# Two-layer transformer: mixed attention, mixture of experts, gated convolutional feed-forward

A Trainium2 kernel in Tile, and a series of changes to it. Each change is traced through the code, then its result is given.

The kernel keeps the activations of 256 tokens transposed in `XT` and runs attention, a mixture of experts, a second mixer and a convolutional feed-forward over them for each layer. The tensor engine accumulates into PSUM banks of pool `ps`, the scalar and vector engines evacuate them, and weights stream by DMA into tiles of 8 KiB per partition. In `moe`, twelve passes (STATIC, then PASSES) gather token rows, run gate, up and down products and scatter the result; `ring_order` deals the weight tiles to the loads, and `tc.If` blocks over REST take the tokens beyond an expert's capacity. Scratch tiles from `tmp` share slots by size: 385 to 1024 bytes go to tag t1k with T1 slots, larger ones to t2k with T2. The waits for data follow from the tile accesses, and a slot is released after the last access to its tile.

## The inputs

The reference program's inputs, by name, type and shape:

~~~text
x: float32 [1, 256, 1024]
c: float32 [1, 1024]
positions: int32 [1, 256]
ada_w: float32 [2, 1024, 6144]
ada_b: float32 [2, 6144]
norm_g: float32 [2, 2, 1024]
final_g: float32 [1024]
diff_w_in: float32 [1, 1024, 3072]
diff_w_out: float32 [1, 1024, 1024]
diff_lambda: float32 [1, 4, 64]
diff_subln_g: float32 [1, 128]
nsa_w_in: float32 [1, 1024, 1840]
nsa_w_out: float32 [1, 1024, 1024]
nsa_cmp_pos: float32 [1, 2, 32, 64]
nsa_cmp_w1: float32 [1, 2, 2048, 256]
nsa_cmp_b1: float32 [1, 2, 256]
nsa_cmp_w2: float32 [1, 2, 256, 64]
moe_w_group: float32 [2, 1024, 4]
moe_b_group: float32 [2, 4]
moe_w_expert: float32 [2, 4, 1024, 8]
moe_b_expert: float32 [2, 4, 8]
moe_w_gate: float32 [2, 32, 1024, 256]
moe_w_up: float32 [2, 32, 1024, 256]
moe_w_down: float32 [2, 32, 256, 1024]
w_in_2: float32 [2, 1024, 2308]
b_forget_2: float32 [2, 4]
sgu_ln_g_2: float32 [2, 256]
sgu_ln_b_2: float32 [2, 256]
sgu_w_2: float32 [2, 4, 128, 128]
sgu_b_2: float32 [2, 4, 128]
pool_w_2: float32 [2, 4, 64, 64]
pool_scale_2: float32 [2, 256]
w_o_2: float32 [2, 1024, 1024]
ln1_g_2: float32 [2, 1024]
ln1_b_2: float32 [2, 1024]
w_up_2: float32 [2, 1024, 5632]
conv_w_2: float32 [2, 3, 5632]
conv_b_2: float32 [2, 5632]
w_down_2: float32 [2, 2816, 1024]
ln2_g_2: float32 [2, 1024]
ln2_b_2: float32 [2, 1024]
~~~

## The kernel

This version passes the check below. Parts that the changes do not touch are left out, as marked.

~~~python
import math
from contextlib import ExitStack
import numpy as np
import concourse.bass as bass
import concourse.tile as tile
from concourse import mybir
F32 = mybir.dt.float32
F32R = mybir.dt.float32r
BF16 = mybir.dt.bfloat16
I32 = mybir.dt.int32
U32 = mybir.dt.uint32
AF = mybir.ActivationFunctionType
OP = mybir.AluOpType
AX = mybir.AxisListType
PSUM = bass.MemoryType.PSUM
S = 256
D = 1024
KT = D // 128
DEPTH = 2
NEG = -1e30
EPS = 1e-6
LN_EPS = 1e-5
ALPHA = (2 * DEPTH) ** 0.25
DFF = 2816
NE = 32
MAGIC = 12582912.0
RING, T1, T2 = 7, 9, 6
NSPLIT = 2
LG = 40
TAIL = 12
COND = 16
POOL_WINDOWS = (2, 4, 8, 16)
C_ID, C_NEG, C_UINC, C_CS, C_INVF, C_IOTA, C_CMPN, C_CMPM, C_BLK, C_LSEL, C_IB, C_KR, C_KC, C_EC, C_CAP, C_M8, C_G8, C_END = \
    np.cumsum([0, 128, 128, 128, 64, 8, 256, 32, 32, 8, 4, 64, 32, 64, 1, 32, 8, 240]).tolist()
VEC_ROWS = {}
_row = 0
for _name, _n in (("c", 8), ("ada_b0", 48), ("norm_g", 32), (None, 128),
                  ("ada_b1", 48), ("nsa_cmp_pos", 32), ("ln1_g_2", 16), ("ln1_b_2", 16), ("ln2_g_2", 16), (None, 256),
                  ("conv_b_2", 88), ("ln2_b_2", 16), ("final_g", 8), ("diff_subln_g", 1), ("nsa_cmp_b1", 4),
                  ("sgu_b_2", 8), (None, 384),
                  ("conv_w_2", 264), ("pool_scale_2", 4)):
    if _name is None:
        _row = _n
        continue
    VEC_ROWS[_name] = _row
    _row += _n
N_VEC = 6
NS = 4
ND = NE - NS
CAP = [128, 128, 96] + [64] * 4 + [32] * 21 + [64] * NS
def _heavy(r, s=0):
    return [(0, 128, r, s)]
def _pair(r, q, s=0):
    return [(0, 64, r, s), (64, 64, q, s)]
def _quad(rs, s=0):
    return [(32 * i, 32, r, s) for i, r in enumerate(rs)]
STATIC = [_pair(ND, ND + 1), _pair(ND + 2, ND + 3)]
PASSES = [_heavy(0), _quad(range(24, 28)), _quad(range(8, 12)), _heavy(1), _quad(range(12, 16)),
          _pair(3, 4), _quad(range(16, 20)), _pair(5, 6), [(0, 64, 2, 0), (64, 32, 2, 64), (96, 32, 7, 0)],
          _quad(range(20, 24))]
REST = [[_heavy(0, 128), _heavy(1, 128), [(0, 64, 2, 96), (64, 32, 2, 160)]],
        [_pair(3, 4, 64), [(0, 32, 5, 64), (32, 32, 6, 64), (64, 32, 7, 32), (96, 32, 8, 32)],
         _quad(range(9, 13), 32), _quad(range(13, 15), 32)],
        [x for e in range(ND, NE) for x in (_heavy(e, 64), [(0, 64, e, 192)])]]
REST_RANKS = [(0, 3), (3, 15), (ND, NE)]
def shape_constants():
    p = np.arange(128)
    cf = np.zeros((128, C_END), np.float32)
    cf[:, C_ID:C_ID + 128] = np.eye(128)
    cf[:, C_NEG:C_NEG + 128] = np.where(p[None, :] > p[:, None], np.float32(NEG), 0)
    cf[:, C_UINC:C_UINC + 128] = p[:, None] <= p[None, :]
    inv_freq = (np.float32(500000.0) ** (-np.arange(0, 16, 2, dtype=np.float32) / np.float32(16))).astype(np.float32)
    pos = np.arange(S, dtype=np.float32)
    ang = pos[:, None] * inv_freq[None, :]
    cos, sin = np.cos(ang).astype(np.float32), np.sin(ang).astype(np.float32)
# ... lines 76 to 105 left out
def emit(tc, A, out, dbg=None):
# ... lines 107 to 109 left out
    with ctx:
        cons = ctx.enter_context(tc.tile_pool(name="cons", bufs=1))
        wp = ctx.enter_context(tc.tile_pool(name="wp", bufs=RING))
        sp = ctx.enter_context(tc.tile_pool(name="sp", bufs=2))
        hp = ctx.enter_context(tc.tile_pool(name="hp", bufs=8))
        tp = ctx.enter_context(tc.tile_pool(name="tp", bufs=2))
        ps = ctx.enter_context(tc.tile_pool(name="ps", bufs=4, space=PSUM))
        def con(shape, name, dt=F32):
            return cons.tile(shape, dt, name=name, tag=name)
        def heap(shape, name, dt=F32):
            return hp.tile(shape, dt, name=name, tag="heap")
        def tmp(shape, name, dt=F32, bufs=None):
            n = int(np.prod(shape[1:])) * (2 if dt == BF16 else 4)
            if n > 1024:
                assert n <= 2048, (name, n)
                return tp.tile(shape, dt, name=name, tag="t2k", bufs=T2)
            if n > 384:
                return tp.tile(shape, dt, name=name, tag="t1k", bufs=T1)
            return tp.tile(shape, dt, name=name, tag=name, bufs=bufs or 2)
        def bank(shape, name, tag="ps", dt=F32):
            return ps.tile(shape, dt, name=name, tag=tag, bufs=4)
        act = nc.scalar.activation
        dve = nc.vector
        pool = nc.gpsimd
        mm = nc.tensor.matmul
        def copy(o, i, eng=0):
            if eng == 0:
                act(o, i, AF.Copy)
            else:
                dve.tensor_copy(o, i)
        vec = heap([128, N_VEC, 128], "vec")
        pool.memset(vec[:, 0, :], 0.0)
        pool.memset(vec[:, 1:, :], 0.0)
        cf = con([128, C_END], "cf")
        nc.sync.dma_start(cf, A["const_f"])
        xn = heap([128, 2, D], "xn")
        def vload(name, src):
            r0 = VEC_ROWS[name]
            n = src.shape[0]
            while n:
                t, r = divmod(r0, 128)
                m = min(n, 128 - r)
                nc.sync.dma_start(vec[r:r + m, t, :], src[src.shape[0] - n:src.shape[0] - n + m, :])
                r0 += m
                n -= m
# ... lines 155 to 158 left out
        def late_vectors():
            vload("final_g", A["final_g"].rearrange("(r q) -> r q", q=128))
            vload("diff_subln_g", A["diff_subln_g"])
            vload("nsa_cmp_b1", A["nsa_cmp_b1"].rearrange("l k (r q) -> (l k r) q", q=128))
            vload("sgu_b_2", A["sgu_b_2"].rearrange("l g q -> (l g) q"))
            vload("pool_scale_2", A["pool_scale_2"].rearrange("l (r q) -> (l r) q", q=128))
            vload("ada_b1", A["ada_b"][1].rearrange("(r q) -> r q", q=128))
            vload("nsa_cmp_pos", A["nsa_cmp_pos"].rearrange("l k (m j) d -> (l k m) (j d)", j=2))
            for nm in ("ln1_g_2", "ln1_b_2", "ln2_g_2", "ln2_b_2", "conv_b_2"):
                vload(nm, A[nm].rearrange("l (r q) -> (l r) q", q=128))
            vload("conv_w_2", A["conv_w_2"].rearrange("l w (r q) -> (l w r) q", q=128))
        ident = cf[:, C_ID:C_ID + 128]
        identb = con([128, 128], "identb", BF16)
        dve.tensor_copy(identb, ident)
        negb = con([128, 128], "negb", BF16)
        dve.tensor_copy(negb, cf[:, C_NEG:C_NEG + 128])
        uinc = cf[:, C_UINC:C_UINC + 128]
        ustrb = con([128, 128], "ustrb", BF16)
        dve.tensor_sub(ustrb, uinc, ident)
        onesb = con([128, 128], "onesb", BF16)
        dve.memset(onesb, 1.0)
        ones = con([128, 1], "ones")
        dve.memset(ones, 1.0)
        b32 = con([128, 64], "b32", BF16)
        dve.memset(b32, 32.0)
        keyb = con([1, 96], "keyb", BF16)
        dve.tensor_copy(keyb, cf[0:1, C_KR:C_KR + 96])
        mean1 = con([128, 1], "mean1")
        dve.memset(mean1, 1.0 / D)
        mean2 = con([128, 1], "mean2")
        dve.memset(mean2, 1.0 / 128)
        epsc = con([128, 2], "epsc")
        dve.memset(epsc[:, 0:1], EPS)
        dve.memset(epsc[:, 1:2], LN_EPS)
        vecT = con([128, N_VEC * 128], "vecT")
        def vector_columns(t):
            p = bank([128, 128], "pvec")
            nc.tensor.transpose(p, vec[:, t, :], ident)
            dve.tensor_copy(vecT[:, t * 128:(t + 1) * 128], p)
        def VC(name, off=0, n=1):
            c = VEC_ROWS[name] + off
            return vecT[:, c:c + n]
        XT = con([128, KT, S], "XT")
        for k2 in range(KT // 2):
            p = bank([128, 2, S], "pxt")
            for kk in range(2):
                for b in range(2):
                    k = 2 * k2 + kk
                    nc.tensor.transpose(p[:, kk, b * 128:(b + 1) * 128], xn[:, b, k * 128:(k + 1) * 128], ident)
            copy(XT[:, 2 * k2:2 * k2 + 2, :], p, k2 % 2)
        def wload(src, shape, name="w"):
            t = wp.tile(shape, F32, name=name, tag="w")
            nc.sync.dma_start(t, src)
            return t
        def split(w, shape):
            hi = sp.tile(shape, F32R, name="whi", tag="whi")
            lo = sp.tile(shape, F32R, name="wlo", tag="wlo")
            n = shape[1] // NSPLIT
            for i in range(NSPLIT):
                s = slice(i * n, i * n + n)
                act(hi[:, s, :], w[:, s, :], AF.Copy)
                dve.tensor_sub(lo[:, s, :], w[:, s, :], hi[:, s, :])
            return hi, lo
        def hilo(src, shape, name):
            hi = heap(shape, name + "h", F32R)
            lo = heap(shape, name + "l", F32R)
            return hi, lo
        def kp(w):
            return w.rearrange("(k p) f -> p k f", p=128)
        def mm3(o, ahi, alo, bhi, blo, start, stop):
            mm(o, alo, bhi, start=start, stop=False, skip_group_check=True)
            mm(o, ahi, blo, start=False, stop=False, skip_group_check=True)
            mm(o, ahi, bhi, start=False, stop=stop, skip_group_check=True)
# ... lines 232 to 249 left out
        def proj_T(hh, hl, chunk, evac, fill=None, korder=tuple(range(KT)), post=None):
# ... lines 251 to 265 left out
            if post:
                post(3)
        modT = [con([128, 6, KT], f"modT{i}") for i in range(DEPTH)]
        cR = con([128, KT, 32], "cR")
        def cond():
            ca = tmp([128, KT], "ca")
            act(ca, VC("c", 0, KT), AF.Silu)
            dve.tensor_copy(cR, ca[:, :, None].to_broadcast([128, KT, 32]))
        def ada(i, v):
            box = []
            def step(c):
# ... lines 277 to 289 left out
                p2 = bank([128, 2, 128], "padaT")
                for h in range(2):
                    nc.tensor.transpose(p2[:, h, :], row[:, h * 128:(h + 1) * 128], ident)
                o = modT[i][:, v, :].rearrange("p (i h) -> p i h", h=2)
                src = p2.rearrange("p h (i q) -> p i h q", q=32)[:, :, :, 0]
                bias = VC(f"ada_b{i}", v * KT, KT).rearrange("p (i h) -> p i h", h=2)
                dve.tensor_add(o, src, bias)
            return [lambda c=c: step(c) for c in range(4)]
        def preload(func, after):
            d = tmp([128, 1], "preload")
            act(d, after, func, scale=0.0, bias=epsc[:, 0:1])
        def sum_squares(p, sq, src, k2, start):
            act(sq[:, 2 * k2:2 * k2 + 2, :], src[:, 2 * k2:2 * k2 + 2, :], AF.Square)
            for k in (2 * k2, 2 * k2 + 1):
                for b in range(2):
                    mm(p[:, b:b + 1], sq[:, k, 128 * b:128 * b + 128], mean1,
                       start=(start and k == 0 and b == 0), stop=(k == KT - 1), skip_group_check=True)
        def rstd_cols(p, eps_col):
            sd = tmp([128, 2], "sd")
            act(sd, p, AF.Sqrt, bias=epsc[:, eps_col:eps_col + 1])
            rt = tmp([128, 2], "rt")
            dve.reciprocal(rt, sd)
            return rt
        def rstd_of(src, eps_col):
            sq = heap([128, KT, S], "sq")
            p = bank([128, 2], "pss")
            for k2 in range(KT // 2):
                sum_squares(p, sq, src, k2, True)
            rt = rstd_cols(p, eps_col)
            r = bank([128, S], "prs")
            for b in range(2):
                nc.tensor.transpose(r[:, b * 128:(b + 1) * 128], rt[:, b:b + 1].to_broadcast([128, 128]), ident)
            return r
        def affine(o, x, scale, bias, on_dve):
            if on_dve:
                dve.tensor_scalar(o, x, scale, bias, op0=OP.mult, op1=OP.add)
            else:
                act(o, x, AF.Identity, scale=scale, bias=bias)
        def mod_scale(i, which):
            a = tmp([128, KT], "nscale")
            dve.scalar_tensor_tensor(a, modT[i][:, 3 * which + 1, :], 1.0, VC("norm_g", (2 * i + which) * KT, KT),
                                     op0=OP.add, op1=OP.mult)
            return a
        def mod_norm(i):
            a = mod_scale(i, 0)
            sh = modT[i][:, 0, :]
            r = rstd_of(XT, 0)
            h = heap([128, KT, S], "h")
            hh, hl = hilo(None, [128, KT, S], "h")
            for k in range(KT):
                dve.scalar_tensor_tensor(h[:, k, :], XT[:, k, :], a[:, k:k + 1], r, op0=OP.mult, op1=OP.mult)
                act(hh[:, k, :], h[:, k, :], AF.Identity, bias=sh[:, k:k + 1])
                dve.scalar_tensor_tensor(hl[:, k, :], h[:, k, :], sh[:, k:k + 1], hh[:, k, :], op0=OP.add,
                                         op1=OP.subtract)
            return hh, hl
        def add_gated(gate):
            def evac(m, p):
                dve.scalar_tensor_tensor(XT[:, m, :], p, gate[:, m:m + 1], XT[:, m, :], op0=OP.mult, op1=OP.add)
            return evac
        def rope(v, heads, cos2, sin2, eng):
            t1 = tmp([128, 8, 16], "rot1")[:, :heads, :]
            t2 = tmp([128, 8, 16], "rot2")[:, :heads, :]
            eng.tensor_mul(t2[:, :, 0:8], v[:, :, 8:16], sin2[:, None, 0:8].to_broadcast([128, heads, 8]))
            eng.tensor_mul(t2[:, :, 8:16], v[:, :, 0:8], sin2[:, None, 8:16].to_broadcast([128, heads, 8]))
            eng.tensor_mul(t1, v[:, :, 0:16], cos2[:, None, :].to_broadcast([128, heads, 16]))
            eng.tensor_add(v[:, :, 0:16], t1, t2)
        cs1 = con([128, 2, 2, 16], "cs1")
        def rope_tables():
            pi = tmp([128, 2], "posi", I32)
# ... lines 359 to 387 left out
        def scores(qT, kz, tag):
            s1 = bank([128, 2, 256], "s1", tag)
            mm(s1, qT[:, 128:256], kz, start=True, stop=False, skip_group_check=True)
            s0 = bank([128, 2, 128], "s0", tag)
            mm(s0, qT[:, 0:128], kz[:, :, 0:128], start=True, stop=False, skip_group_check=True)
            return s0, s1
        def mask(s0, s1):
            nb = negb[:, None, :].to_broadcast([128, 2, 128])
            mm(s1[:, :, 128:256], identb, nb, start=False, stop=True, skip_group_check=True)
            mm(s0, identb, nb, start=False, stop=True, skip_group_check=True)
# ... lines 398 to 409 left out
        def scale_p(p0, p1, r):
            for c in range(2):
                pool.tensor_mul(p0[:, c, :], p0[:, c, :], r[:, 0, c:c + 1].to_broadcast([128, 128]))
                if c == 0:
                    dve.tensor_scalar(p1[:, c, :], p1[:, c, :], r[:, 1, c:c + 1], None, op0=OP.mult)
                else:
                    pool.tensor_mul(p1[:, c, :], p1[:, c, :], r[:, 1, c:c + 1].to_broadcast([128, 256]))
        def transpose_p(a0, a1, eng):
            p = bank([128, 384], "pat")
            nc.tensor.transpose(p[:, 0:128], a0, ident)
            nc.tensor.transpose(p[:, 128:256], a1[:, 0:128], ident)
            nc.tensor.transpose(p[:, 256:384], a1[:, 128:256], ident)
            o = tmp([128, 384], "at", bufs=4)
            copy(o, p, eng)
            return o
        def qk_transposes(view, n, dst, zero_pad):
            for j in range(0, n, 2):
                p = bank([128, 2, S], "ptr")
                for jj in range(2):
                    for b in range(2):
                        nc.tensor.transpose(p[:, jj, b * 128:(b + 1) * 128], view(j + jj, b), ident)
                if not zero_pad:
                    copy(dst[:, j:j + 2, :], p, (j // 2) % 2)
                else:
                    copy(dst(j)[0:64, :, 0, :], p[0:64], 0)
                    copy(dst(j)[64:128, :, 1, :], p[64:128], 1)
        def diff_attention(hh, hl, gate, fill, before_out):
            W = A["diff_w_in"][0]
# ... lines 438 to 441 left out
            lam = tmp([128, 4, 64], "lam")
            nc.sync.dma_start(lam, bass.AP(tensor=A["diff_lambda"].tensor, offset=A["diff_lambda"].offset,
                                      ap=[[0, 128], [64, 4], [1, 64]]))
            lt = tmp([128, 2, 64], "lamt")
# ... lines 446 to 453 left out
            def evac(b, c0, n, p):
                g = c0 // 512
                dst = (qn, kn, vn)[g // 2][:, b, (g % 2) * 512:(g % 2) * 512 + 512]
                act(dst, p, AF.Copy, scale=0.125 if g < 2 else 1.0)
                if g < 4:
                    rope(dst.rearrange("p (h d) -> p h d", d=64), 8, cs1[:, b, 0, :], cs1[:, b, 1, :], pool)
# ... lines 460 to 469 left out
            def head_scores(h):
                s0, s1 = scores(qT[:, h, :], kz[h // 4][:, h % 4, :, :], "acc")
                mask(s0, s1)
                p0, p1, r = softmax(s0, s1)
                dve.tensor_scalar(r[:, :, 1], r[:, :, 1], lamf, None, op0=OP.mult)
                for b, p in ((0, p0), (1, p1)):
                    n = 128 * b + 128
                    pool.tensor_mul(p[:, 1, :], p[:, 1, :], r[:, b, 1:2].to_broadcast([128, n]))
                    dve.scalar_tensor_tensor(p[:, 0, :], p[:, 0, :], r[:, b, 0:1], p[:, 1, :], op0=OP.mult,
                                             op1=OP.subtract)
                return p0, p1
# ... lines 481 to 522 left out
        def nsa_attention(hh, hl, gate, fill, before_out):
            W = A["nsa_w_in"][0]
            qn = heap([128, 2, 8, 2, 64], "nqn")
            kv = heap([128, 2, 816], "nkv")
            KZ = heap([128, 2, 2, S], "nkz")
            pool.memset(KZ, 0.0)
            XK = heap([128, 2, 1024], "ncx")
            X = XK[:, 0].rearrange("p (j m c) -> p j m c", j=2, m=16)
# ... lines 531 to 608 left out
            VP = heap([128, 1536], "nvp")
            VB = VP[:, 0:1024].rearrange("p (g h d) -> p g h d", g=2, h=8)
# ... lines 611 to 656 left out
            def head_scores(h, g):
                s0, s1 = scores(qT[:, h, :], KZ[:, g], "acc")
                mask(s0, s1)
                p0, p1, r = softmax(s0, s1)
                dve.tensor_mul(r, r, gt[:, :, g, h, 1:3])
                scale_p(p0, p1, r)
                return p0, p1
# ... lines 664 to 689 left out
            def chunk(j):
                w = wp.tile([128, KT, 256], F32, name="w", tag="w")
                for g in range(2):
                    nc.sync.dma_start(w[64 * g:64 * g + 64],
                                      A["nsa_w_out"][0, 512 * g:512 * g + 512, 256 * j:256 * j + 256]
                                      .rearrange("(h d) f -> d h f", d=64))
                return w
            proj_T(oh, ol, chunk, add_gated(gate), post=before_out())
        wr, br_ = {}, {}
        def router_loads(i):
            wr[i] = con([128, KT, LG], "wr")
            br_[i] = con([128, LG], "br")
            pool.memset(wr[i], 0.0)
            pool.memset(br_[i], -3e38)
            nc.sync.dma_start(wr[i][:, :, 0:4], kp(A["moe_w_group"][i]))
            for g in range(4):
                nc.sync.dma_start(wr[i][:, :, 8 + 8 * g:16 + 8 * g], kp(A["moe_w_expert"][i, g]))
            bg, be = A["moe_b_group"][i], A["moe_b_expert"][i]
            nc.sync.dma_start(br_[i][:, 0:4], bass.AP(tensor=bg.tensor, offset=bg.offset, ap=[[0, 128], [1, 4]]))
            nc.sync.dma_start(br_[i][:, 8:LG], bass.AP(tensor=be.tensor, offset=be.offset, ap=[[0, 128], [1, 32]]))
        def top8(x, name):
            v = tmp([128, 2, 8], name + "v", bufs=1)
            j = tmp([128, 2, 8], name + "i", U32, bufs=1)
            for b in range(2):
                dve.max(v[:, b, :], x[:, b, :])
            for b in range(2):
                dve.max_index(j[:, b, :], v[:, b, :], x[:, b, :])
            f = tmp([128, 2, 8], name + "f", bufs=1)
            dve.tensor_copy(f, j)
            return v, f
        def slots(tag, n):
            return [{"w": wp, "whi": sp, "wlo": sp, "heap": hp}[tag].tile([128, 2048], F32, name="ew", tag=tag)
                    for _ in range(n)]
        def eload(w, name, i, e, eng, **kw):
            kt = 2 if name == "down" else KT
            w = w.rearrange("p (k f) -> p k f", k=kt)
            eng.dma_start(w, A["moe_w_" + name][i, e].rearrange("e (p k) f -> p (e k) f", k=kt), **kw)
            return w
        def static_loads(i):
            ring = slots("w", RING) + slots("heap", 3)
            keys = [(nm, e) for P in STATIC for nm in ("gate", "up") for _, _, e, _ in P]
            keys += [("down", e) for P in STATIC for _, _, e, _ in P]
            return ring, {(nm, r): eload(w, nm, i, slice(r - ND, r - ND + 1), nc.sync)
                          for w, (nm, r) in zip(ring, keys)}
        def router(i):
# ... lines 735 to 753 left out
            def take(k2):
                if not box:
                    box.extend([bank([128, 2, LG + 1], "plg"), heap([128, KT, S], "sq")])
                pl, sq = box
                for k in (2 * k2, 2 * k2 + 1):
                    for b in range(2):
                        mm(pl[:, b, 0:LG], XT[:, k, 128 * b:128 * b + 128], wra[:, k, :], start=(k == 0 and b == 0),
                           stop=(k == KT - 1), skip_group_check=True)
                sum_squares(pl[:, :, LG], sq, XT, k2, False)
            return as2, lgb, box, take
        def moe(i, gate, prepared):
# ... lines 765 to 772 left out
            for b in range(2):
                for c in range(2):
                    p = bank([128, 512], "phn")
                    for q in range(4):
                        nc.tensor.transpose(p[:, q * 128:(q + 1) * 128], XT[:, 4 * c + q, b * 128:(b + 1) * 128], ident)
                    pv = p.rearrange("t (p k) -> t k p", k=KT)
                    hv, lv, xv = (x[:, b, :].rearrange("t (k p) -> t k p", k=KT)[:, :, 64 * c:64 * c + 64]
# ... lines 780 to 828 left out
            over = tmp([1, 4], "over", bufs=1)
            for c, (lo, hi) in enumerate([(0, NE)] + REST_RANKS):
                dve.tensor_reduce(over[:, c:c + 1], short[:, lo:hi], axis=AX.X, op=OP.max)
            overi = tmp([1, 4], "overi", I32, bufs=1)
            dve.tensor_scalar(over, over, 0.0, None, op0=OP.max)
            dve.tensor_copy(overi, over)
            pr = bank([128, 2, 32], "prank")
            mm(pr[:, 0, :], ustrb, memb[:, 0, 0, :], start=True, stop=True, skip_group_check=True)
            mm(pr[:, 1, :], onesb, memb[:, 0, 0, :], start=False, stop=False, skip_group_check=True)
            mm(pr[:, 1, :], ustrb, memb[:, 1, 0, :], start=False, stop=True, skip_group_check=True)
            rc = tmp([128, 2, 2, 32], "rc", bufs=1)
            dve.scalar_tensor_tensor(rc[:, :, 0, :], pr, 1.0, memb[:, :, 0, :], op0=OP.add, op1=OP.mult)
            dve.tensor_scalar(rc[:, :, 0, :], rc[:, :, 0, :], -1.0, None, op0=OP.add)
            def covered(blocks):
                return max(row + M for row, M, _, _ in blocks)
            def gather(passes, hg=None, Pb=None):
                n = 128 * len(passes)
                if Pb is None:
                    Pb = tmp([128, 2, 256], "Pb", BF16)
                for i, blocks in enumerate(passes):
                    if covered(blocks) < 128:
                        dve.memset(Pb[:, :, 128 * i + covered(blocks):128 * i + 128], 0.0)
                    for row, M, r, s0 in blocks:
                        for b in range(2):
                            place = rk[:, b, r:r + 1] if Pb is not Pbs else rc[:, b, 0, r - ND:r - ND + 1]
                            dve.tensor_scalar(Pb[:, b, 128 * i + row:128 * i + row + M], iota[:, s0:s0 + M], place, None,
                                              op0=OP.is_equal)
                Pr = tmp([128, 2, 256], "Pr", F32R)
                act(Pr[:, :, 0:n], Pb[:, :, 0:n], AF.Copy)
                if hg is None:
                    hg = heap([128, KT, 256], "hg")
                for k2 in range(KT // 2):
                    p = bank([128, 2, 256], "pg")
                    for kk in range(2):
                        k = 2 * k2 + kk
                        for b in range(2):
                            for part in range(2):
                                mm(p[:, kk, 0:n], hn[part][:, b, k * 128:(k + 1) * 128], Pr[:, b, 0:n],
                                   start=(b == 0 and part == 0), stop=(b == 1 and part == 1), skip_group_check=True)
                    for kk in range(2):
                        k = 2 * k2 + kk
                        affine(hg[:, k, 0:n], p[:, kk, 0:n], as2[:, 0, k:k + 1], as2[:, 1, k:k + 1], kk == 1)
                return passes, Pb, hg
            def weights(gathered):
                passes, Pb, hg = gathered
                res = []
                for i, blocks in enumerate(passes):
                    rows = slice(128 * i, 128 * i + 128)
                    p = bank([128, 2, 128], "pPT", dt=BF16)
                    for b in range(2):
                        nc.tensor.transpose(p[:, b, :], Pb[:, b, rows], identb)
                    t = tmp([128, S], "PT", F32R)
                    act(t, p.rearrange("p b s -> p (b s)"), AF.Copy)
                    p = bank([128, 3], "pcw")
                    if covered(blocks) < 128:
                        dve.memset(p, 0.0)
                    for b in range(2):
                        for row, M, r, s0 in blocks:
                            mm(p[row:row + M, :], Pb[:, b, 128 * i + row:128 * i + row + M], c3[:, b, r, :],
                               start=(b == 0), stop=(b == 1), skip_group_check=True)
                    cws = tmp([128, 1], "cws", bufs=4)
                    dve.tensor_reduce(cws, p, axis=AX.X, op=OP.add)
                    res.append((blocks, hg[:, :, rows], t, cws))
                return res
            Pbs = con([128, 2, 256], "Pbs", BF16)
            P = gather(STATIC, Pb=Pbs)
            eg = tmp([128, 2, 8], "eg", bufs=1)
            dve.tensor_sub(eg, lg[:, :, 0:8], gv[:, :, 0:1].to_broadcast([128, 2, 8]))
            act(eg, eg, AF.Exp)
            pt = tmp([128, 2], "ptop", bufs=1)
            dve.tensor_reduce(pt, eg[:, :, 0:4], axis=AX.X, op=OP.add)
            dve.reciprocal(pt, pt)
            e2 = tmp([128, 2], "e2", bufs=1)
            dve.tensor_sub(e2, ev_[:, :, 1], ev_[:, :, 0])
            act(e2, e2, AF.Exp)
            den = tmp([128, 2], "den", bufs=1)
            dve.tensor_scalar(den, e2, 1.0, None, op0=OP.add)
            dve.reciprocal(den, den)
            wt = tmp([128, 2, 2], "wt", bufs=1)
            dve.tensor_mul(wt[:, 0, :], den, pt)
            dve.tensor_mul(wt[:, 1, :], wt[:, 0, :], e2)
            o2 = tmp([128, 2, 32], "o2", bufs=1)
            dve.tensor_sub(o2, memb[:, :, 0, :], o1)
            for b in range(2):
                dve.tensor_scalar(o1[:, b, :], o1[:, b, :], wt[:, 0, b:b + 1], None, op0=OP.mult)
                dve.scalar_tensor_tensor(rc[:, b, 1, :], o2[:, b, :], wt[:, 1, b:b + 1], o1[:, b, :], op0=OP.mult,
                                         op1=OP.add)
            prT = bank([64, 2, 128], "prcT")
            for b in range(2):
                nc.tensor.transpose(prT[:, b, :], rc[:, b].rearrange("p c e -> p (c e)"), ident)
            rcT = tmp([64, 2, 128], "rcT")
            act(rcT, prT, AF.Copy)
            prs = bank([128, 2, 2, 32], "prs")
            for b in range(2):
                mm(prs[:, b].rearrange("p c e -> p (c e)"), rcT[:, b, :], Q2, start=True, stop=True,
                   skip_group_check=True)
            rk = tmp([128, 2, 32], "rk", bufs=1)
            dve.tensor_copy(rk, prs[:, :, 0, :])
            c3 = tmp([128, 2, 32, 3], "c3", BF16, bufs=1)
            rem = tmp([128, 2, 32], "rem", bufs=1)
# ... lines 929 to 935 left out
            def reg(c, r, engine):
                return nc.values_load(ids[0:1, c, r:r + 1], engines=[engine], min_val=0, max_val=(NE - 1, S)[c],
                                      skip_runtime_bounds_check_because="a place in a permutation of the experts, or a"
                                      " number of tokens")
            slot = [0]
            ring_order = []
            def load(nm, r):
                if (nm, r) in statics:
                    return statics[nm, r]
                if slot[0] == 0:
                    new = slots("whi", 2) + slots("wlo", 2)
                    both = new + ring
                    js = [j % len(both) for j in range(3 * NE - len(statics) - TAIL)]
                    last = sorted(range(len(new), len(new) + RING), key=lambda j: len(js) - js[::-1].index(j))
                    ring_order.extend([both[j] for j in js + [last[j % RING] for j in range(TAIL)]])
                w = ring_order[slot[0]]
                slot[0] += 1
                SP = mybir.EngineType.SP
                if r >= ND:
                    return eload(w, nm, i, slice(r - ND, r - ND + 1), nc.sync)
                kw = {"cond": reg(1, r, SP) > 0} if r >= COND else {}
                return eload(w, nm, i, bass.ds(reg(0, r, SP), 1), nc.sync, **kw)
            def experts(blocks):
                return list(dict.fromkeys(b[2] for b in blocks))
            def glu(P, p):
                blocks, hg, PT, cws = P
                sg = tmp([128, 256], "sg")
                act(sg, p[:, 0, :], AF.Silu)
                a = tmp([128, 2, 128], "aa")
                dve.scalar_tensor_tensor(a.rearrange("r f p -> r p f"), sg.rearrange("r (p f) -> r p f", f=2), cws,
                                         p[:, 1, :].rearrange("r (p f) -> r p f", f=2), op0=OP.mult, op1=OP.mult)
                return blocks, a, PT
            def up(P):
                blocks, hg = P[:2]
                p = bank([128, 2, 256], "pgu")
                if covered(blocks) < 128:
                    dve.memset(p, 0.0)
                w = [{r: load(nm, r) for r in experts(blocks)} for nm in ("gate", "up")]
                for g in range(2):
                    for k in range(KT):
                        for row, M, r, s0 in blocks:
                            mm(p[row:row + M, g, :], hg[:, k, row:row + M], w[g][r][:, k, :],
                               start=(g == 0 and k == 0), stop=(k == KT - 1), skip_group_check=True)
                return glu(P, p)
            def scatter(p, dh, PT, last):
                yh = tmp([128, 512], "yh", F32R)
                yl = tmp([128, 512], "yl", F32R)
                act(yh, p, AF.Copy)
                dve.tensor_sub(yl, p, yh)
                for mq in range(4):
                    m = 4 * dh + mq
                    c = slice(128 * mq, 128 * mq + 128)
                    mm(acc[m // 2][:, m % 2, :], yl[:, c], PT, start=(not started[0] and m % 2 == 0), stop=False,
                       skip_group_check=True)
                    mm(acc[m // 2][:, m % 2, :], yh[:, c], PT, start=False, stop=last, skip_group_check=True)
                started[0] = started[0] or dh == 1
            def hidden_T(a):
                pa = bank([128, 2, 128], "paT")
                for f in range(2):
                    nc.tensor.transpose(pa[:, f, :], a[:, f, :], ident)
                aT = tmp([128, 2, 128], "aT")
                dve.tensor_copy(aT, pa)
                return aT
# ... lines 999 to 1013 left out
            def rest(blocks):
                P = weights(gather([blocks], rest_hg))[0]
                hg = P[1]
                def rload(nm, r):
                    e = slice(r - ND, r - ND + 1) if r >= ND else bass.ds(reg(0, r, mybir.EngineType.Pool), 1)
                    return eload(rest_w[0], nm, i, e, pool)
                p = bank([128, 2, 256], "pgu")
                if covered(blocks) < 128:
                    dve.memset(p, 0.0)
                for g, nm in enumerate(("gate", "up")):
                    for e in experts(blocks):
                        w = rload(nm, e)
                        for row, M, r, s0 in blocks:
                            for k in range(KT if r == e else 0):
                                mm(p[row:row + M, g, :], hg[:, k, row:row + M], w[:, k, :],
                                   start=(g == 0 and k == 0), stop=(k == KT - 1), skip_group_check=True)
                _, a, PT = glu(P, p)
# ... lines 1031 to 1035 left out
                for e in experts(blocks):
                    w = rload("down", e)
                    for row, M, r, s0 in blocks:
                        for dh in range(2 if r == e else 0):
                            for f in range(2):
                                mm(py[dh][row:row + M, :], aT[:, f, row:row + M], w[:, f, 512 * dh:512 * dh + 512],
# ... lines 1042 to 1044 left out
            def flag(c):
                return nc.values_load(overi[0:1, c:c + 1], min_val=0, max_val=S,
                                      skip_runtime_bounds_check_because="a number of tokens")
            rest_hg = heap([128, KT, 256], "hg")
            rest_w = slots("heap", 1)
            for m2 in range(4):
# ... lines 1051 to 1053 left out
            with tc.If(flag(0) > 0):
                for c, group in enumerate(REST):
                    with tc.If(flag(c + 1) > 0):
                        for blocks in group:
                            rest(blocks)
            todo = STATIC + PASSES
            preload(AF.Silu, epsc[:, 0:1])
            P = weights(P)
            prev = None
            for j in range(len(todo)):
                cur = up(P.pop(0))
                if not P and j + 1 < len(todo):
                    P = weights(gather(todo[j + 1:j + 3]))
                if prev is not None:
                    down(prev, False)
                prev = cur
# ... lines 1070 to 1073 left out
        def dump(name):
            if name in dbg:
                nc.sync.dma_start(dbg[name], XT)
        def layer_norm(g, b, last=False):
            mu = bank([128, S], "pmean")
            for k in range(KT):
                mm(mu, mean1.to_broadcast([128, 128]), XT[:, k, :], start=(k == 0), stop=(k == KT - 1))
            for k2 in range(KT // 2):
                s = slice(2 * k2, 2 * k2 + 2)
                dve.tensor_sub(XT[:, s, :], XT[:, s, :], mu[:, None, :].to_broadcast([128, 2, S]))
            r = rstd_of(XT, 1)
            hh = hl = None
            if not last:
                hh, hl = hilo(None, [128, KT, S], "f")
            for k2 in range(KT // 2):
                s = slice(2 * k2, 2 * k2 + 2)
                dve.tensor_mul(XT[:, s, :], XT[:, s, :], r[:, None, :].to_broadcast([128, 2, S]))
                for k in (2 * k2, 2 * k2 + 1):
                    affine(XT[:, k, :], XT[:, k, :], g[:, k:k + 1], b[:, k:k + 1], k % 4 == 3)
                if not last:
                    act(hh[:, s, :], XT[:, s, :], AF.Copy)
                    dve.tensor_sub(hl[:, s, :], XT[:, s, :], hh[:, s, :])
            return hh, hl
        def add_scaled(m, p):
            dve.scalar_tensor_tensor(XT[:, m, :], XT[:, m, :], ALPHA, p, op0=OP.mult, op1=OP.add)
        second = {}
        def bcast(dst, src, n):
            nc.sync.dma_start(dst, bass.AP(tensor=src.tensor, offset=src.offset, ap=[[0, 128], [1, n]]))
        def second_small(l):
            bfc, lng, lnb = con([128, 4], "bfc"), con([128, 256], "lng"), con([128, 256], "lnb")
            swT, pwz = con([128, 4, 128], "swT"), con([128, 2, 128], "pwz")
            second[l] = bfc, lng, lnb, swT, pwz
            pool.memset(pwz, 0.0)
# ... lines 1107 to 1112 left out
            for g in range(4):
                nc.tensor.transpose(p[:, g, :], sw[:, g, :], ident)
                nc.sync.dma_start(pwz[64 * (g % 2):64 * (g % 2) + 64, g // 2, 64 * (g % 2):64 * (g % 2) + 64],
                                  A["pool_w_2"][l, g])
            dve.tensor_mul(swT, p, uinc[:, None, :].to_broadcast([128, 4, 128]))
        def mixer(l, hh, hl):
            W = A["w_in_2"][l]
# ... lines 1120 to 1133 left out
            L = gL[:, 1].rearrange("p (h q) -> p h q", h=4)
# ... lines 1135 to 1148 left out
            def pair_qk(src, j0):
                qk_transposes(lambda j, b: src[:, b, 128 * j:128 * j + 128], 2, qT[:, j0:j0 + 2, :], False)
                qk_transposes(lambda j, b: src[:, b, 256 + 128 * j:256 + 128 * j + 128], 2,
                              lambda j: kz[:, j0:j0 + 2, :, :], True)
# ... lines 1153 to 1186 left out
            R = tmp([128, S], "lf_R", bufs=1)
# ... lines 1188 to 1244 left out
            def pair_scores(j):
                s0, s1 = scores(qT[:, j, :], kz[:, j, :, :], "ps")
                if j >= 2:
                    for c in range(2):
                        h = 2 * (j - 2) + c
                        mm(s1[:, c, :], L[:, h, 128:256], R, start=False, stop=False, skip_group_check=True)
                        mm(s0[:, c, :], L[:, h, 0:128], R[:, 0:128], start=False, stop=False, skip_group_check=True)
                mask(s0, s1)
                p0, p1, r = softmax(s0, s1)
                scale_p(p0, p1, r)
                return p0, p1
# ... lines 1256 to 1282 left out
        def ffn(l, hh, hl):
            Wu, Wd = A["w_up_2"][l], A["w_down_2"][l]
            acc = [bank([128, 2, S], "acc", "acc") for _ in range(4)]
            NJ = DFF // 256
            NM = 2 * DFF // 128
            def conv(p, m, name):
                u = tmp([128, S], name)
                cw = [VC("conv_w_2", (3 * l + w) * NM + m) for w in range(3)]
                act(u, p, AF.Identity, scale=cw[2], bias=VC("conv_b_2", l * NM + m))
                dve.scalar_tensor_tensor(u[:, 1:], p[:, 0:S - 1], cw[1], u[:, 1:], op0=OP.mult, op1=OP.add)
                dve.scalar_tensor_tensor(u[:, 2:], p[:, 0:S - 2], cw[0], u[:, 2:], op0=OP.mult, op1=OP.add)
                return u
# ... lines 1295 to 1317 left out
            def down(j, P):
                ah, al = P
                w = wload(kp(Wd[256 * j:256 * j + 256, :]), [128, 2, D])
                wh, wl = split(w, [128, 2, D])
                for f in range(2):
                    for m in range(KT):
                        c = slice(128 * m, 128 * m + 128)
                        mm3(acc[m // 2][:, m % 2, :], wh[:, f, c], wl[:, f, c], ah[:, f, :], al[:, f, :],
                            j == 0 and f == 0 and m % 2 == 0, j == NJ - 1 and f == 1)
# ... lines 1327 to 1338 left out
        def fill(n):
            for _ in range(n):
                if jobs:
                    jobs.pop(0)()
# ... lines 1343 to 1357 left out
        def before_out(i):
            fill(99)
            prepared[:] = router(i)
            return prepared[3]
# ... lines 1362 to 1398 left out
_INS = ["x", "c", "positions", "ada_w", "ada_b", "norm_g", "final_g", "diff_w_in", "diff_w_out", "diff_lambda",
# ... lines 1400 to 1403 left out
def kernel(**inputs):
# ... lines 1405 to 1410 left out
    for name, a in sources.items():
        arrays[f"in_{name}_dram"] = a
        aps[name] = nc.dram_tensor(f"in_{name}_dram", a.shape, mybir.dt.from_np(a.dtype), kind="ExternalInput").ap()
    out = nc.dram_tensor("out_0_dram", (1, S, D), F32, kind="ExternalOutput").ap()
# ... lines 1415 to 1419 left out
~~~

## The check

Each version is built for the chip and then run in the instruction-level simulator with its race detector on. The run must end, and the outputs must be finite and agree with the reference within bounds. A version can fail by a data race (a PSUM bank conflict among them), a semaphore race, a deadlock, NaN or inf, wrong values, a read of memory that it has not written, or a refusal by the build. The simulator fills memory that was never written with NaN and refuses most reads of bytes that still belong to an earlier tile. Tile gives a tile its slot at its first write; tiles of one tag take their slots in the order in which the code first writes them, while other ready work may be reordered; a deadlock over slots is found when the kernel is built.

## Change 1, to the kernel above

~~~diff
--- before.py
+++ after.py
@@ -24,7 +24,7 @@
 DFF = 2816
 NE = 32
 MAGIC = 12582912.0
-RING, T1, T2 = 7, 9, 6
+RING, T1, T2 = 6, 13, 8
 NSPLIT = 2
 LG = 40
 TAIL = 12
@@ -850,7 +850,7 @@
                         dve.memset(Pb[:, :, 128 * i + covered(blocks):128 * i + 128], 0.0)
                     for row, M, r, s0 in blocks:
                         for b in range(2):
-                            place = rk[:, b, r:r + 1] if Pb is not Pbs else rc[:, b, 0, r - ND:r - ND + 1]
+                            place = rk[:, b, r:r + 1] if r < ND else rc[:, b, 0, r - ND:r - ND + 1]
                             dve.tensor_scalar(Pb[:, b, 128 * i + row:128 * i + row + M], iota[:, s0:s0 + M], place, None,
                                               op0=OP.is_equal)
                 Pr = tmp([128, 2, 256], "Pr", F32R)
@@ -890,8 +890,7 @@
                     dve.tensor_reduce(cws, p, axis=AX.X, op=OP.add)
                     res.append((blocks, hg[:, :, rows], t, cws))
                 return res
-            Pbs = con([128, 2, 256], "Pbs", BF16)
-            P = gather(STATIC, Pb=Pbs)
+            P = gather(STATIC, Pb=con([128, 2, 256], "Pbs", BF16))
             eg = tmp([128, 2, 8], "eg", bufs=1)
             dve.tensor_sub(eg, lg[:, :, 0:8], gv[:, :, 0:1].to_broadcast([128, 2, 8]))
             act(eg, eg, AF.Exp)
~~~

The change sets RING to 6, T1 to 13 and T2 to 8, chooses place by r < ND, and passes the STATIC Pb tile inline. Two things are to be checked: whether the w, t1k and t2k slots together still fit SBUF, and whether ring_order gives every gate and up load of one up call its own tile, the last of PASSES included.

A `w` slot is 8192 bytes per partition, a t1k slot 1024, a t2k slot 2048. One `w` slot fewer pays exactly for four t1k slots (4096) and two t2k slots (4096), so the total stands.

With nine static loads, `js` has 96 - 9 - 12 = 75 entries modulo 13, and `last` is 4 to 9. The last `up` (ranks 20 to 23) starts at entry 73 and gets tiles 8, 9, 4, 5, 6, 7, 8, 9: two up loads share tiles with gate loads of the same call. Wrong values would show in the simulator; slots are settled earlier, at build.

`rc` is 512 bytes, hence t1k, and `if r < ND else rc` makes the third REST group read it. The first `with tc.If(flag(c + 1) > 0):` body makes three `rest` calls, each writing `Pb`, `PT`, `sg`, `aa` and `aT`: 15 tiles on 13 slots. The body is scheduled as one unit and starts once its 13 slots are free. `rc` keeps one while the third group, behind the first, still has to read it. Twelve are free: deadlock.

Verdict: it deadlocks.

Result: the version deadlocked.

~~~text
DeadlockException: Deadlock detected!
Tile Pb_2095 (needed by I-2094, BassTileConditionalBlock from kernel.py::1055) is waiting for a slot of tag 't1k' of pool 'tp' (bufs=13); only 1 of that tag's slots is held (by rc_1971), but this control-flow block can't start until as many are free as its body uses.
If the tiles on a line above must be live at the same time, raise bufs= for their tag or give some of them another tag.
  line 1414, in kernel: with tile.TileContext(nc) as tc:
~~~

## Change 2, to the kernel above

~~~diff
--- before.py
+++ after.py
@@ -24,7 +24,7 @@
 DFF = 2816
 NE = 32
 MAGIC = 12582912.0
-RING, T1, T2 = 7, 9, 6
+RING, T1, T2 = 6, 9, 9
 NSPLIT = 2
 LG = 40
 TAIL = 12
@@ -850,7 +850,7 @@
                         dve.memset(Pb[:, :, 128 * i + covered(blocks):128 * i + 128], 0.0)
                     for row, M, r, s0 in blocks:
                         for b in range(2):
-                            place = rk[:, b, r:r + 1] if Pb is not Pbs else rc[:, b, 0, r - ND:r - ND + 1]
+                            place = rk[:, b, r:r + 1] if r < ND else rc[:, b, 0, r - ND:r - ND + 1]
                             dve.tensor_scalar(Pb[:, b, 128 * i + row:128 * i + row + M], iota[:, s0:s0 + M], place, None,
                                               op0=OP.is_equal)
                 Pr = tmp([128, 2, 256], "Pr", F32R)
@@ -890,8 +890,7 @@
                     dve.tensor_reduce(cws, p, axis=AX.X, op=OP.add)
                     res.append((blocks, hg[:, :, rows], t, cws))
                 return res
-            Pbs = con([128, 2, 256], "Pbs", BF16)
-            P = gather(STATIC, Pb=Pbs)
+            P = gather(STATIC, Pb=con([128, 2, 256], "Pbs", BF16))
             eg = tmp([128, 2, 8], "eg", bufs=1)
             dve.tensor_sub(eg, lg[:, :, 0:8], gv[:, :, 0:1].to_broadcast([128, 2, 8]))
             act(eg, eg, AF.Exp)
~~~

The change sets RING to 6 and T2 to 9, chooses place by r < ND, and passes the STATIC Pb tile inline. Two things are to be checked: whether the gate and up tiles that load hands to one up call stay distinct where ring_order goes over to its TAIL entries, and whether rc, read again in REST, leaves enough of the nine t1k slots.

`static_loads` fills 6 + 3 ring tiles, so 87 loads go through `ring_order`: `js` takes 96 - 9 - 12 = 75 entries modulo 13, and the TAIL cycles over tiles 4 to 9. Ahead of the last `up` stand 48 gate and up loads and 25 down loads. Its eight loads take entries 73 to 80: tiles 8 and 9 from `js`, then 4 to 9. The up loads of ranks 22 and 23 land in the gate tiles of ranks 20 and 21. That fault needs a run to show, and the build stops before it.

At 512 bytes `rc` belongs to t1k, and ranks 28 to 31 in REST's third group now read it. A `rest` call writes `Pb`, `PT`, `sg`, `aa` and `aT`, all t1k; the first group's conditional body makes three calls, 15 tiles, and so uses all nine slots. Being one scheduling unit, it needs them free at its start. Eight are. `rc` stays held while the third group, which waits behind that body, still has to read it, so neither can proceed.

Verdict: it deadlocks.

Result: the version deadlocked.

~~~text
DeadlockException: Deadlock detected!
Tile Pb_2095 (needed by I-2094, BassTileConditionalBlock from kernel.py::1055) is waiting for a slot of tag 't1k' of pool 'tp' (bufs=9); only 1 of that tag's slots is held (by rc_1971), but this control-flow block can't start until as many are free as its body uses.
If the tiles on a line above must be live at the same time, raise bufs= for their tag or give some of them another tag.
  line 1414, in kernel: with tile.TileContext(nc) as tc:
~~~

## Change 3, to the kernel above

~~~diff
--- before.py
+++ after.py
@@ -55,9 +55,8 @@
 def _quad(rs, s=0):
     return [(32 * i, 32, r, s) for i, r in enumerate(rs)]
 STATIC = [_pair(ND, ND + 1), _pair(ND + 2, ND + 3)]
-PASSES = [_heavy(0), _quad(range(24, 28)), _quad(range(8, 12)), _heavy(1), _quad(range(12, 16)),
-          _pair(3, 4), _quad(range(16, 20)), _pair(5, 6), [(0, 64, 2, 0), (64, 32, 2, 64), (96, 32, 7, 0)],
-          _quad(range(20, 24))]
+PASSES = [_quad(range(8, 12)), _quad(range(12, 16)), _quad(range(24, 28)), _heavy(0), _pair(5, 6),
+          _quad(range(16, 20)), _pair(3, 4), _heavy(1), _quad(range(20, 24)), [(0, 64, 2, 0), (64, 32, 2, 64), (96, 32, 7, 0)]]
 REST = [[_heavy(0, 128), _heavy(1, 128), [(0, 64, 2, 96), (64, 32, 2, 160)]],
         [_pair(3, 4, 64), [(0, 32, 5, 64), (32, 32, 6, 64), (64, 32, 7, 32), (96, 32, 8, 32)],
          _quad(range(9, 13), 32), _quad(range(13, 15), 32)],
~~~

The change puts the ten entries of PASSES in another order and leaves their blocks as they were. Two things are to be checked: whether every tile in ring_order is written by an unconditional load before one with rank COND or above may skip it, and whether the tiles of one up call stay distinct where ring_order passes from js to its TAIL entries.

`load` passes a `cond` only for ranks 16 to 27. The ten ring tiles are each written in `static_loads`, which passes none. The four tiles of `new` are entries 0 to 3. STATIC takes its gates, its ups and the downs of ranks 28 and 29 from `statics`, so the first entries go to `up` of `_quad(range(8, 12))`: the gates of ranks 8 to 11 write tiles 0 to 3 unconditionally. A later skipped load leaves older, finite weights for a rank without tokens.

86 loads use `ring_order`: `js` has 74 entries modulo 14, and `last` is 4 to 10. An `up` call takes at most eight consecutive entries, which differ inside `js`. Ahead of ranks 20 to 23 stand 44 gate and up loads and 23 down loads, so that call takes entries 67 to 74: tiles 11, 12, 13, 0, 1, 2, 3 and, from the TAIL, 4. One down load takes 5, and the closing `up` of ranks 2 and 7 takes 6, 7, 8, 9. No call repeats a tile, and each rank keeps its rows.

Verdict: it passes the check.

Result: the version passed the check.

## Change 4, to the kernel above

~~~diff
--- before.py
+++ after.py
@@ -27,7 +27,7 @@
 RING, T1, T2 = 7, 9, 6
 NSPLIT = 2
 LG = 40
-TAIL = 12
+TAIL = 9
 COND = 16
 POOL_WINDOWS = (2, 4, 8, 16)
 C_ID, C_NEG, C_UINC, C_CS, C_INVF, C_IOTA, C_CMPN, C_CMPM, C_BLK, C_LSEL, C_IB, C_KR, C_KC, C_EC, C_CAP, C_M8, C_G8, C_END = \
@@ -971,6 +971,8 @@
                 if covered(blocks) < 128:
                     dve.memset(p, 0.0)
                 w = [{r: load(nm, r) for r in experts(blocks)} for nm in ("gate", "up")]
+                tiles = [id(x.tensor) for y in w for x in y.values()]
+                assert len(set(tiles)) == len(tiles)
                 for g in range(2):
                     for k in range(KT):
                         for row, M, r, s0 in blocks:
~~~

The change sets TAIL to 9 and adds to up an assertion that its gate and up loads have different tensors. Two things are to be checked: whether id(x.tensor) on the views that eload returns tells one tile from another, and whether ring_order, with js three entries longer, gives each up call tiles that none of its own later loads overwrites.

`eload` returns a rearranged view of the tile it was handed, and a view carries its tile's tensor. All views of a call stay alive in `w` while the list is built, so two ids agree only where two loads got one tile. The two STATIC calls hold ring tiles 0 to 3 and 4 to 7, which differ.

`js` now has 96 - 10 - 9 = 77 entries modulo 14 and ends in 0 to 6. Sorted by last use, `last` is 7, 8, 9, 10, 4, 5, 6, so the TAIL runs 7, 8, 9, 10, 4, 5, 6, 7, 8. Inside `js`, eight consecutive entries differ. The last `up`, ranks 20 to 23, follows 48 gate and up loads and 24 down loads, and takes entries 72 to 79: tiles 2 to 6 from `js`, then 7, 8, 9. They are eight different tiles.

The down loads behind it take 10, 4, 5, 6, 7, 8. They stand after that call's matmuls in the code, and the tracked tile accesses order each overwrite behind those reads. The assertion holds, and no load of a call lands on another's tile.

Verdict: it passes the check.

Result: the version passed the check.

## Change 5, on top of change 3

~~~diff
--- before.py
+++ after.py
@@ -27,7 +27,7 @@
 RING, T1, T2 = 7, 9, 6
 NSPLIT = 2
 LG = 40
-TAIL = 12
+TAIL = 9
 COND = 16
 POOL_WINDOWS = (2, 4, 8, 16)
 C_ID, C_NEG, C_UINC, C_CS, C_INVF, C_IOTA, C_CMPN, C_CMPM, C_BLK, C_LSEL, C_IB, C_KR, C_KC, C_EC, C_CAP, C_M8, C_G8, C_END = \
@@ -849,7 +849,7 @@
                         dve.memset(Pb[:, :, 128 * i + covered(blocks):128 * i + 128], 0.0)
                     for row, M, r, s0 in blocks:
                         for b in range(2):
-                            place = rk[:, b, r:r + 1] if Pb is not Pbs else rc[:, b, 0, r - ND:r - ND + 1]
+                            place = rk[:, b, r:r + 1] if r < ND else rc[:, b, 0, r - ND:r - ND + 1]
                             dve.tensor_scalar(Pb[:, b, 128 * i + row:128 * i + row + M], iota[:, s0:s0 + M], place, None,
                                               op0=OP.is_equal)
                 Pr = tmp([128, 2, 256], "Pr", F32R)
@@ -970,6 +970,8 @@
                 if covered(blocks) < 128:
                     dve.memset(p, 0.0)
                 w = [{r: load(nm, r) for r in experts(blocks)} for nm in ("gate", "up")]
+                tiles = [id(x.tensor) for y in w for x in y.values()]
+                assert len(set(tiles)) == len(tiles)
                 for g in range(2):
                     for k in range(KT):
                         for row, M, r, s0 in blocks:
~~~

The change sets TAIL to 9, chooses place by r < ND, and asserts in up that the loaded tensors differ. Two things are to be checked: whether ring_order under the present PASSES order keeps the tiles of each up call distinct, and whether rc column r - ND holds in REST the same ranks as rk column r, with its t1k slot still held.

`js` has 96 - 10 - 9 = 77 entries modulo 14, and `last` is 7, 8, 9, 10, 4, 5, 6. The `up` of ranks 20 to 23 takes entries 67 to 74, tiles 11, 12, 13, 0, 1, 2, 3, 4. The closing `up` of ranks 2 and 7 takes entries 76 to 79, tiles 6, 7, 8, 9. All differ, so the assertion holds.

`rc[:, :, 0, :]` is complete before the STATIC gather; the later write goes to `rc[:, b, 1, :]`. Rank r loads expert r - ND through `slice(r - ND, r - ND + 1)`, so column r - ND has that expert's places. The values are right, but the slot is not free.

`rc` is 512 bytes, hence t1k, and its last reader moves from the `prT` transposes into REST's third group. The first `with tc.If(flag(c + 1) > 0):` body has three `rest` calls with five t1k tiles each (`Pb`, `PT`, `sg`, `aa`, `aT`), 15 on nine slots. Scheduled as one unit, it starts only with nine free. Eight are free while the third group still has to read `rc`, and that group follows the first: the build deadlocks.

Verdict: it deadlocks.

Result: the version deadlocked.

~~~text
DeadlockException: Deadlock detected!
Tile Pb_2097 (needed by I-2096, BassTileConditionalBlock from kernel.py::1057) is waiting for a slot of tag 't1k' of pool 'tp' (bufs=9); only 1 of that tag's slots is held (by rc_1973), but this control-flow block can't start until as many are free as its body uses.
If the tiles on a line above must be live at the same time, raise bufs= for their tag or give some of them another tag.
  line 1416, in kernel: with tile.TileContext(nc) as tc:
~~~
